# A change to a kernel

A Trainium2 kernel in Tile. Each change is traced through the code before it is run; then its result is given, and at the end why.

## The inputs

From the reference program:

~~~python
D_MODEL = 1024
BATCH = 1
SEQ = 512
DEPTH = 2
CTX_LEN = 256
GRID_W = 64
BRANCH_WIDTH = D_MODEL // 2
N_BRANCHES = 3
RET_HEADS = 4
RET_V_DIM = BRANCH_WIDTH // RET_HEADS
RET_QK_DIM = RET_V_DIM // 2
RET_CHUNK = 128
SGU_WIDTH = BRANCH_WIDTH
SGU_GROUPS = 4
SGU_CHUNK = 128
ATT_HEAD_DIM = 64
ATT_HEADS = BRANCH_WIDTH // ATT_HEAD_DIM
ATT_KV_HEADS = 2
ATT_GROUP = ATT_HEADS // ATT_KV_HEADS
WINDOW = 128
ATT_BLOCK = 128
ROPE_BASE = 10000.0
N_EXPERTS = 16
EXPERT_FF = D_MODEL
CAPACITY_FACTOR = 2
EPS = 1e-6
NEG_INF = -1e30
IN_LAYOUT = (
    ('ret_q', RET_HEADS * RET_QK_DIM),
    ('ret_k', RET_HEADS * RET_QK_DIM),
    ('ret_v', RET_HEADS * RET_V_DIM),
    ('ret_g', RET_HEADS * RET_V_DIM),
    ('sgu_u', SGU_WIDTH),
    ('sgu_v', SGU_WIDTH),
    ('att_q', ATT_HEADS * ATT_HEAD_DIM),
    ('att_k', ATT_KV_HEADS * ATT_HEAD_DIM),
    ('att_v', ATT_KV_HEADS * ATT_HEAD_DIM),
    ('gates', N_BRANCHES * D_MODEL),
)
_drawn_inputs = setup_inputs
def setup_inputs(seed: int = 0) -> dict:
    key = jax.random.key(seed)
    ks = jax.random.split(key, 24)
    f32 = jnp.float32
    D = D_MODEL
    def nrm(k, shape, s):
        return jax.random.normal(k, shape, f32) * s
    hidx = jnp.arange(RET_HEADS, dtype=f32)
    base_logit = jnp.log(jnp.power(2.0, 5.0 + hidx) - 1.0)
    return {
        'x': nrm(ks[0], (BATCH, SEQ, D), 1.0),
        'c': nrm(ks[1], (BATCH, D), 1.0),
        'ctx': nrm(ks[2], (BATCH, CTX_LEN, D), 1.0),
        'c_ctx': nrm(ks[3], (D,), 1.0),
        'w_mod': nrm(ks[4], (DEPTH, D, 6 * D), 0.5 * D ** -0.5),
        'b_mod': nrm(ks[5], (DEPTH, 6 * D), 0.02),
        'norm1_g': 1.0 + nrm(ks[6], (DEPTH, D), 0.02),
        'norm2_g': 1.0 + nrm(ks[7], (DEPTH, D), 0.02),
        'w_in': nrm(ks[8], (DEPTH, D, IN_WIDTH), D ** -0.5),
        'ret_decay_fwd': base_logit + nrm(ks[9], (DEPTH, RET_HEADS), 0.05),
        'ret_decay_bwd': base_logit + nrm(ks[10], (DEPTH, RET_HEADS), 0.05),
        'sgu_w': nrm(ks[11], (DEPTH, SGU_GROUPS, SGU_CHUNK, SGU_CHUNK), SGU_CHUNK ** -0.5),
        'sgu_b': 1.0 + nrm(ks[12], (DEPTH, SGU_GROUPS, SGU_CHUNK), 0.02),
        'q_norm_g': 1.0 + nrm(ks[13], (DEPTH, ATT_HEAD_DIM), 0.02),
        'k_norm_g': 1.0 + nrm(ks[14], (DEPTH, ATT_HEAD_DIM), 0.02),
        'attn_sink': nrm(ks[15], (DEPTH, ATT_HEADS), 0.5),
        'w_branch': nrm(ks[16], (DEPTH, N_BRANCHES, BRANCH_WIDTH, D), BRANCH_WIDTH ** -0.5),
        'w_out': nrm(ks[17], (DEPTH, D, D), D ** -0.5),
        'w_router': nrm(ks[18], (DEPTH, D, N_EXPERTS), D ** -0.5),
        'w_exp_gate': nrm(ks[19], (DEPTH, N_EXPERTS, D, EXPERT_FF), D ** -0.5),
        'w_exp_up': nrm(ks[20], (DEPTH, N_EXPERTS, D, EXPERT_FF), D ** -0.5),
        'w_exp_down': nrm(ks[21], (DEPTH, N_EXPERTS, EXPERT_FF, D), EXPERT_FF ** -0.5),
    }
def setup_inputs(seed=0):
    import zlib
    import numpy as np
    out = dict(_drawn_inputs(seed))
    spreads = {}
    factors = {'norm1_g': 5.653,
     'norm2_g': 5.82,
     'sgu_b': 8.0,
     'q_norm_g': 8.0,
     'k_norm_g': 8.0,
     'attn_sink': 8.0}
    for name, (base, spread) in spreads.items():
        noise = np.random.default_rng([zlib.crc32(name.encode()), seed]).standard_normal(out[name].shape)
        drawn = base * np.exp(spread * noise) if base else spread * noise
        out[name] = jnp.asarray(drawn.astype(out[name].dtype))
    for name, factor in factors.items():
        out[name] = (out[name] * factor).astype(out[name].dtype)
    return out
~~~

## The kernel

This version passes the check below. Parts that the changes do not touch are left out, as marked.

~~~python
from contextlib import ExitStack
import concourse.bass as bass
import concourse.tile as tile
from concourse import mybir
from concourse._compat import with_exitstack
F32 = mybir.dt.float32
F32R = mybir.dt.float32r
BF16 = mybir.dt.bfloat16
I32 = mybir.dt.int32
U32 = mybir.dt.uint32
AF = mybir.ActivationFunctionType
OP = mybir.AluOpType
AX = mybir.AxisListType
PSUM = bass.MemoryType.PSUM
NOSYNC = mybir.DependencyInfo(mybir.DependencyClass.NoSync, mybir.DependencyReason.DATA)
DRAM = bass.MemoryType.DRAM
EPS = 1e-6
C_ID, C_RP, C_RN, C_M0, C_M1, C_COS, C_SIN, C_POS, C_HALF, C_SLOT, C_END = 0, 128, 256, 384, 512, 640, 768, 896, 904, 905, 969
LAT = 4
NT = 6
LEFT, RIGHT = "left", "right"
NU = (24, 23)
SR = (0.12, 0.2)
SR2 = 0.2
BG = 4
AR = (0.17, 0.12)
NW = (3, 5)
HP = 400
HC = -400
# ... lines 30 to 32 left out
SM = 4
RG = [0, 1, 2, 3, 4, 5]
SB = 3
SD = 2
UNITS = [0, 1, 2, 3, 4, 5]
NX = 5
LP = 500
NE = (9, 2), (17, 1)
@with_exitstack
def hybrid_kernel(ctx: ExitStack, tc: tile.TileContext, x, c, cx, c_ctx, w_mod, b_mod, norm1_g, norm2_g, w_in,
# ... lines 43 to 45 left out
    V, S, G, T = nc.vector, nc.scalar, nc.gpsimd, nc.tensor
    dma = nc.sync.dma_start
    def bcast(src, offset, n, parts=128):
        return bass.AP(tensor=src.tensor, offset=src.offset + offset, ap=[[0, parts], [1, n]])
    def pool(name, side):
        return tc.tile_pool(name=name, bufs=1, side=side, reuse_waits="tile")
    const = ctx.enter_context(tc.tile_pool(name="const", bufs=1))
    stat = ctx.enter_context(tc.tile_pool(name="stat", bufs=4))
    dram = ctx.enter_context(tc.tile_pool(name="dram", bufs=1, space=DRAM))
    mods = dram.tile([2, 2, 6144], F32, name="mods")
    hrows = dram.tile([768, 1025], F32, name="hrows")
    xl0 = dram.tile([512, 1024], F32, name="xl0")
    xc0 = dram.tile([256, 1024], F32, name="xc0")
    out_rows = out[0]
    tab = const.tile([128, C_END], F32, name="tab")
# ... lines 61 to 64 left out
    dec = const.tile([128, 2, 8], F32, name="dec")
    sdma(dec[:, 0], bcast(ret_decay_fwd, 0, 8))
    sdma(dec[:, 1], bcast(ret_decay_bwd, 0, 8))
    gains = const.tile([128, 2, 2, 64], F32, name="gains")
    sdma(gains[:, 0].rearrange("p l d -> p (l d)"), bcast(q_norm_g, 0, 128))
    sdma(gains[:, 1].rearrange("p l d -> p (l d)"), bcast(k_norm_g, 0, 128))
    sink = const.tile([128, 16], F32, name="sink")
    sdma(sink, bcast(attn_sink, 0, 16))
    mhalf = const.tile([128, 8], F32, name="mhalf")
    G.memset(mhalf, -0.5)
    cT = const.tile([128, 8, 32], F32, name="cT")
    G.memset(cT, 0.0)
    ngT = const.tile([128, 2, 2, 8], F32, name="ngT")
    ones = const.tile([128, 128], F32, name="ones")
    G.memset(ones, 1.0)
    ones16 = const.tile([128, 128], BF16, name="ones16")
    G.memset(ones16, 1.0)
    upper = const.tile([128, 128], BF16, name="upper")
    V.tensor_scalar(upper, tab[:, C_RP:C_RP + 128], 0.0, None, op0=OP.is_gt)
    lg = const.tile([128, 2, 8], F32, name="lg")
    d1 = const.tile([128, 2, 8], F32, name="d1")
    d2 = const.tile([128, 2, 8], F32, name="d2")
    d3 = const.tile([128, 2, 8], F32, name="d3")
# ... lines 88 to 100 left out
    def rstd_of(ms, n):
        r = stat.tile([128, 8], F32, name="rs_r", bufs=8)
        G.tensor_scalar(r[:, :n], ms, EPS, None, op0=OP.add)
        G.tensor_tensor(r[:, :n], r[:, :n], mhalf[:, :n], op=OP.pow)
        return r[:, :n]
    def stored(t):
        return xl0[t * 128:(t + 1) * 128, :] if t < LAT else xc0[(t - LAT) * 128:(t - LAT + 1) * 128, :]
    feat = [const.tile([128, 4, 2, 8], F32, name=f"feat{l}") for l in range(2)]
    KIND = {0: 0, 1: 1, 3: 2, 4: 3}
    def dense_phase(l):
# ... lines 111 to 119 left out
        up = left.enter_context(pool(f"up{l}", LEFT))
        ps = [None, None, 0, 0]
        def open_psum(name, mm, sm):
            if ps[1] is not None:
                ps[1].close()
            ps[1] = ExitStack()
            ps[0] = ps[1].enter_context(tc.tile_pool(name=f"{name}{l}", bufs=1, space=PSUM, reuse_waits="tile"))
            ps[2:] = mm, sm
        open_psum("pa", 3, 5)
        def u(dt=F32, shape=(128, 512)):
            return up.tile(list(shape), dt, name="u", bufs=NU[l])
        def big():
            return lp.tile([128, 1024], F32, name="big", bufs=4)
        def mm_bank():
            return ps[0].tile([128, 512], F32, name="mm", bufs=ps[2])
        def sm_bank():
            if not ps[3]:
                return mm_bank()
            return ps[0].tile([128, 512], F32, name="sm", bufs=ps[3])
        def split(src, hi, lo):
            S.copy(hi, src)
            V.tensor_tensor(lo, src, hi.bitcast(F32), op=OP.subtract)
        pend = []
        def soon(n, fn, *args):
            pend.append([n, fn, args])
        def later(n, fn, *args):
            soon(8 * n + 7, fn, *args)
        def run_due(everything=False):
            for p in pend:
                p[0] -= 1
            while everything and pend:
                _, fn, args = pend.pop(0)
                fn(*args)
            due = [p for p in pend if p[0] < 0]
            pend[:] = [p for p in pend if p[0] >= 0]
            for _, fn, args in due:
                fn(*args)
        def mod_out(ml, i, hf, bt, rows, pos, n):
# ... lines 158 to 170 left out
            if i > 1:
                for r in rows:
                    for h in hf:
                        p = pos(r, h)
                        c0 = i * 1024 + 512 * h
                        sdma(mods[ml, r:r + 1, c0:c0 + 512], bt[p:p + 1, :])
        def mod_first(wpool):
            for h in range(2):
                mp = mm_bank()
                for kb in range(8):
                    w = wpool.tile([128, 2, 512], F32, name="m", bufs=10)
# ... lines 182 to 197 left out
        def mods_later(items):
            for ml, i in items:
                rows = (0, 1) if ml == 0 or i < 2 else (0,)
                acc = {r: big() for r in rows}
                for kb in range(8):
                    w = big()
                    dma(w, w_mod[ml, kb * 128:(kb + 1) * 128, i * 1024:(i + 1) * 1024])
                    for r in rows:
                        sc = cT[:, kb, r:r + 1]
                        if kb:
                            V.scalar_tensor_tensor(acc[r], w, sc, acc[r], op0=OP.mult, op1=OP.add)
                        else:
                            V.tensor_scalar(acc[r], w, sc, None, op0=OP.mult)
                    yield
                bt = u()
# ... lines 213 to 219 left out
                for r in rows:
                    for h in range(2):
                        j = 32 * (2 * r + h)
                        T.matmul(b[j:j + 32, :], ones[:, 0:32], acc[r][:, 512 * h:512 * h + 512], start=True, stop=True,
                                 tile_position=(0, j))
                V.tensor_tensor(bt[:n], b[:n], bt[:n], op=OP.add)
# ... lines 226 to 231 left out
        def rows_of(t):
            if last:
                return stored(t)
            return x[0, t * 128:(t + 1) * 128, :] if t < LAT else cx[0, (t - LAT) * 128:(t - LAT + 1) * 128, :]
        def rstd_rows(src, scr):
            ms = stat.tile([128, 1], F32, name="ms")
            S.activation(scr, src, AF.Square, scale=1.0 / 32, accum_out=ms)
            return rstd_of(ms, 1)
# ... lines 240 to 242 left out
        def load_x(t):
            xin[t] = big()
            dma(xin[t], rows_of(t))
        def scale_x(t, early=False):
            r = rstd_rows(xin[t], u(BF16, (128, 1024)))
            if early:
                V.tensor_scalar(xin[t], xin[t], r, None, op0=OP.mult)
            else:
                S.activation(xin[t], xin[t], AF.Copy, scale=r)
        def turn_x(t):
            r = t // LAT
            if r not in hs2:
                hs2[r] = [hp.tile([128, 8, 256 if r else 512], F32R, name=f"hT{r}", bufs=2) for _ in range(2)]
            q = slice(128 * (t % LAT), 128 * (t % LAT) + 128)
            hT[t] = [a[:, :, q] for a in hs2[r]]
            xt = xin.pop(t)
# ... lines 259 to 265 left out
        def hsplit(t):
            hi, lo = hT[t]
            r = 0 if t < LAT else 1
            for n in range(2):
                h = u()
                for k in range(4):
                    kb = 4 * n + k
                    ks = slice(128 * k, 128 * k + 128)
                    scl, sh = feat[l][:, 1, r, kb:kb + 1], feat[l][:, 0, r, kb:kb + 1]
                    if n:
# ... lines 276 to 279 left out
        def granule(parts, n=512):
            raw = wp.tile([128, 2, 512], F32, name="raw", bufs=NW[0])[:, :, :n]
            for part, ap in parts:
                dma(raw[part], ap)
            hi = wp.tile([128, 2, 512], F32R, name="whi", bufs=NW[1])[:, :, :n]
            lo = wp.tile([128, 2, 512], F32R, name="wlo", bufs=NW[1])[:, :, :n]
            split(raw, hi, lo)
            return hi, lo
        def load_w(src, n=512):
            return [granule([(slice(0, 128), src[g * 256:(g + 1) * 256, :].rearrange("(k p) f -> p k f", p=128))], n)
                    for g in range(src.shape[0] // 256)]
        steps = [iter(()), 0.0, 0.0]
        attention = [iter(()), 0.0, 0.0]
        def advance(job):
            job[2] += job[1]
            while job[2] >= 1.0:
                job[2] -= 1.0
                next(job[0], None)
        def product(acts, w, n=512):
# ... lines 299 to 310 left out
            return b[:, :n]
        def project(c0, n, ts):
            w = load_w(w_in[l, :, c0:c0 + n], n)
            for t in ts:
                yield t, product(hT[t], w, n)
        def turned(acts, w, i):
            b = mm_bank()
            nb = 2 * len(w)
            m, blocks = (512, (i,)) if i < 4 else (256, (2 * i - 8, 2 * i - 7))
            for j, f in enumerate(blocks):
                o, fs = b[:, m * j:m * j + m], slice(128 * f, 128 * f + 128)
                for kb in range(nb):
                    whi, wlo = w[kb // 2]
# ... lines 324 to 333 left out
        def acts_of(parts):
            return {r: (lambda kb, p=p: [a[:, kb] for a in p]) for r, p in parts.items()}
        units = list(range(4)) if last else UNITS
        hacts = {r: (lambda kb, r=r: [a[:, kb] for a in hs2[r]]) for r in streams}
        def wide(r, dt=F32):
            return up.tile([128, 4, 256 if r else 512], dt, name=f"br{r}", bufs=2 - (last and r))
        if not last:
            cc = u()[0:48, 0:128]
            dma(cc[0:8], c.rearrange("o (k p) -> (o k) p", p=128))
# ... lines 343 to 349 left out
            for t in first[:2]:
                load_x(t)
            with pool("m0", RIGHT) as m0:
                mod_first(m0)
        else:
# ... lines 355 to 358 left out
        for t in first[:2]:
            scale_x(t, True)
            turn_x(t)
        for t in first[2:4]:
# ... lines 363 to 366 left out
        dk = lp.tile([128, 4, 4], F32, name="dk")
        for i, (d, col) in enumerate(((0, 0), (1, 1), (0, 2), (1, 3))):
            V.tensor_scalar(dk[:, i], lg[:, d, 4 * l:4 * l + 4], tab[:, C_POS + col:C_POS + col + 1], None, op0=OP.mult)
        cdx = lp.tile([128, 4], F32, name="cdx")
# ... lines 371 to 384 left out
        def branch_parts(rs=streams):
            return {r: (wide(r, F32R), wide(r, F32R)) for r in rs}
        def to_branch(src, parts, t):
            b = sm_bank()
            for k in range(4):
                T.transpose(b[:, 128 * k:128 * k + 128], src[:, 128 * k:128 * k + 128], ident)
            q = slice(128 * (t % LAT), 128 * (t % LAT) + 128)
            split(b.rearrange("p (k q) -> p k q", k=4), *[a[:, :, q] for a in parts[t // LAT]])
        merged = {}
        def gates(i, n, start=None):
            gt = {}
            c0 = 3328 + i * 1024 + n * 512
            w = load_w(w_in[l, :, c0:c0 + 512])
            for j, k in enumerate(units):
                b = turned(hacts, w, k)
                if j == start:
                    run_due(True)
                    open_psum("pb", 3, 0)
                    attention[:2] = attend_all(), AR[l]
# ... lines 404 to 406 left out
        def merge(i, parts, n, gt, then=None):
# ... lines 408 to 410 left out
            else:
                sv = src.rearrange("(v g d) f -> v d g f", v=2, g=4)
                w = [granule([(slice(64 * v, 64 * v + 64), sv[v][:, 2 * g:2 * g + 2, :]) for v in range(2)])
                     for g in range(2)]
            acts = acts_of(parts)
            for k in units:
# ... lines 417 to 420 left out
                else:
                    V.scalar_tensor_tensor(gt[k], gt[k], 1.0, b, op0=OP.add, op1=OP.mult)
                    (V if then is not None and k == units[-1] else G).tensor_tensor(merged[k, n], merged[k, n], gt[k],
                                                                                   op=OP.add)
                if then is not None:
                    soon(SM, then, k, n)
        qkT, qdT, kd, vr = {}, {}, {}, {}
        qds, vrs = {}, {}
        def place(wides, t):
            r = t // LAT
            if r not in wides:
                wides[r] = wide(r)
            w = wides[r].rearrange("p k q -> p (k q)")
            return w[:, 512 * (t % LAT):512 * (t % LAT) + 512]
# ... lines 435 to 460 left out
        def ret_turn(t, z, qd):
            b1 = sm_bank()
            for i in range(4):
                T.transpose(b1[:, 128 * i:128 * i + 128], z[:, 128 * i:128 * i + 128], ident)
            qkT[t] = u(shape=(128, 4, 128))
            S.copy(qkT[t].rearrange("p a q -> p (a q)"), b1)
            b2 = sm_bank()
            for h in range(4):
                T.transpose(b2[:, 128 * h:128 * h + 128], qd[:, h].rearrange("p a d -> p (a d)"), ident)
            qdT[t] = place(qds, t).rearrange("p (a q) -> p a q", a=4)
            S.copy(qdT[t].rearrange("p a q -> p (a q)"), b2)
# ... lines 472 to 485 left out
        U = {}
        def state(t):
            if t not in st_:
                st_[t] = u(shape=(128, 4, 128))
            return st_[t]
        def step(dst, src, upd, d):
            p = slice(64 * d, 64 * d + 64)
            for h in range(4):
                V.scalar_tensor_tensor(dst[p, h], src[p, h], cdx[p, h:h + 1], upd[p, h], op0=OP.mult, op1=OP.add)
        def update(t):
            b = sm_bank()
            for h in range(4):
                T.matmul(b[:, 128 * h:128 * h + 128], kd[t][:, h].rearrange("p a d -> p (a d)"),
                         vr[t][:, 128 * h:128 * h + 128], start=True, stop=True)
            U[t] = u(shape=(128, 4, 128))
            S.copy(U[t].rearrange("p h e -> p (h e)"), b)
            if t == 5:
                if not last:
                    G.memset(state(4)[0:64], 0.0)
                    G.tensor_copy(state(4)[64:128], U[5][64:128])
# ... lines 506 to 519 left out
        def ret_scores(t):
            ba, bb = sm_bank(), sm_bank()
            for h in range(4):
                p = slice(64 * (h % 2), 64 * (h % 2) + 64)
                T.matmul((bb if h % 2 else ba)[:, 128 * (h // 2):128 * (h // 2) + 128], qkT[t][p, 2 + h // 2, :],
                         qkT[t][p, h // 2, :], start=True, stop=True)
            sT = u(shape=(128, 2, 2, 128))
            dv = dT.rearrange("p (a b) i -> p a b i", b=2)
            for o, b in enumerate((ba, bb)):
                V.tensor_tensor(sT[:, :, o], b[:, 0:256].rearrange("p (a i) -> p a i", a=2), dv[:, :, o], op=OP.mult)
            later(1, ret_out, t, sT)
        def ret_out(t, sT):
            bo = sm_bank()
            for h in range(4):
                T.matmul(bo[:, 128 * h:128 * h + 128], sT[:, h // 2, h % 2, :], vr[t][:, 128 * h:128 * h + 128],
                         start=True, stop=False)
                T.matmul(bo[:, 128 * h:128 * h + 128], qdT[t][:, h, :], st_[t][:, h, :], start=False, stop=True)
            mv = stat.tile([128, 4, 2], F32, name="mv")
            for h in range(4):
                bs = stat.tile([128, 6], F32, name="bs")
# ... lines 540 to 550 left out
            if all(k in ys for k in mine):
                ret.update(branch_parts((r,)))
                for i, k in enumerate(mine):
                    soon(SB + SD * i, to_branch, ys[k], ret, k)
        for t, b in project(1024, 512, RG if not last else toks):
            rg[t] = u()
            S.activation(rg[t], b, AF.Silu)
# ... lines 558 to 575 left out
        for t, b in project(2048, 512, toks):
            g = u()
            S.activation(g, b, AF.Gelu_apprx_tanh)
            bs = stat.tile([128, 6], F32, name="bs")
            mv = stat.tile([128, 4, 2], F32, name="mv")
            V.bn_stats(bs, g)
            V.bn_aggr(mv[:, 0], bs)
            r = rstd_of(mv[:, 0, 1:2], 1)
            V.tensor_scalar(g, g, mv[:, 0, 0:1], r, op0=OP.subtract, op1=OP.mult)
            gv[t] = g
        sgu = branch_parts()
        def mix(k, g):
            bm = sm_bank()
            if k < 4:
                cuts = [(t, k) for t in range(LAT)]
            else:
                cuts = [(t, 2 * k - 8 + j) for j in range(2) for t in (4, 5)]
            for q, (t, f) in enumerate(cuts):
                T.matmul(bm[:, 128 * q:128 * q + 128], gv[t][:, 128 * f:128 * f + 128], wsT[:, f, :], start=True,
                         stop=True)
            for f in sorted({f for _, f in cuts}):
                qs = [q for q, c in enumerate(cuts) if c[1] == f]
                n = len(qs)
                V.tensor_tensor(bm[:, 128 * qs[0]:128 * qs[0] + 128 * n].rearrange("p (q i) -> p q i", q=n),
                                bm[:, 128 * qs[0]:128 * qs[0] + 128 * n].rearrange("p (q i) -> p q i", q=n),
                                sgub[:, f:f + 1, :].to_broadcast([128, n, 128]), op=OP.add)
            V.tensor_tensor(g, g, bm, op=OP.mult)
            ks = slice(k, k + 1) if k < 4 else slice(2 * k - 8, 2 * k - 6)
            split(g.rearrange("p (k q) -> p k q", k=ks.stop - ks.start), *[a[:, ks] for a in sgu[k // 4]])
        w = load_w(w_in[l, :, 1536:2048])
        for k in units:
            g = u()
            S.activation(g, turned(hacts, w, k), AF.Gelu_apprx_tanh)
            later(1, mix, k, g)
        gq = lp.tile([128, 2, 2, 32], F32, name="gq")
        V.tensor_scalar(gq[:, 0], gains[:, 0, l].rearrange("p (a d) -> p a d", a=2), 0.125, None, op0=OP.mult)
        V.tensor_copy(gq[:, 1], gains[:, 1, l].rearrange("p (a d) -> p a d", a=2))
        ra = u(shape=(128, 2, 4, 2, 32))
        rb = u(shape=(128, 2, 4, 2, 32))
        for i in range(2):
            for a in range(2):
                G.tensor_tensor(ra[:, i, :, a], cos, gq[:, i, a:a + 1, :].to_broadcast([128, 4, 32]), op=OP.mult)
                V.scalar_tensor_tensor(rb[:, i, :, a], sin, 1.0 if a else -1.0,
                                       gq[:, i, 1 - a:2 - a, :].to_broadcast([128, 4, 32]), op0=OP.mult, op1=OP.mult)
        kT = lp.tile([128, 768], F32, name="kT")
        av = {}
        qT = {}
        def qk_norm(b, nh, i, t):
            n = nh * 64
            z = u()
            S.copy(z[:, :n], b)
            o = u()
            S.activation(o[:, :n], b, AF.Square, scale=0.125)
            ss = stat.tile([128, 8], F32, name="ssq")
            V.tensor_reduce(ss[:, :nh], o[:, :n].rearrange("p (h d) -> p h d", d=64), axis=AX.X, op=OP.add)
            r = rstd_of(ss[:, :nh], nh)
            zv = z[:, :n].rearrange("p (h d) -> p h d", d=64)
            V.tensor_tensor(zv, zv, r[:, :, None].to_broadcast([128, nh, 64]), op=OP.mult)
            z4 = z[:, :n].rearrange("p (h a d) -> p h a d", a=2, d=32)
            if t < LAT:
                t1 = u(shape=(128, 8, 2, 32))
                t2 = u(shape=(128, 8, 2, 32))
                for a in range(2):
                    V.tensor_tensor(t1[:, :nh, a], z4[:, :, a], ra[:, i, t, a:a + 1, :].to_broadcast([128, nh, 32]),
                                    op=OP.mult)
                    G.tensor_tensor(t2[:, :nh, a], z4[:, :, 1 - a],
                                    rb[:, i, t, a:a + 1, :].to_broadcast([128, nh, 32]), op=OP.mult)
                if nh == 8:
                    ov = o.rearrange("p (g v a d) -> p g v a d", g=4, v=2, a=2)
                    for v in range(2):
                        V.tensor_tensor(ov[:, :, v], t1[:, 4 * v:4 * v + 4], t2[:, 4 * v:4 * v + 4], op=OP.add)
                else:
                    V.tensor_tensor(o[:, :n].rearrange("p (h a d) -> p h a d", a=2, d=32), t1[:, :nh], t2[:, :nh],
                                    op=OP.add)
            else:
                gb = gq[:, i].rearrange("p a d -> p (a d)")[:, None, :]
                if nh == 8:
                    ov = o.rearrange("p (g v d) -> p g v d", g=4, v=2)
                    for v in range(2):
                        V.tensor_tensor(ov[:, :, v], zv[:, 4 * v:4 * v + 4], gb.to_broadcast([128, 4, 64]), op=OP.mult)
                else:
                    V.tensor_tensor(o[:, :n].rearrange("p (h d) -> p h d", d=64), zv, gb.to_broadcast([128, nh, 64]),
                                    op=OP.mult)
            return o
        def k_turn(t, o):
            bt = sm_bank()
            T.transpose(bt[:, 0:128], o[:, 0:128], ident)
            V.tensor_copy(kT[:, 128 * t:128 * t + 128], bt[:, 0:128])
        def q_turn(t, o):
            bt = sm_bank()
            for g in range(4):
                T.transpose(bt[:, 128 * g:128 * g + 128], o[:, 128 * g:128 * g + 128], ident)
            qT[t] = u(shape=(128, 4, 128))
            S.copy(qT[t].rearrange("p g q -> p (g q)"), bt)
        for t, b in project(3072, 256, order):
            av[t] = lp.tile([128, 128], F32, name="av", bufs=6)
            S.copy(av[t], b[:, 128:256])
            later(2, k_turn, t, qk_norm(b[:, 0:128], 2, 1, t))
        for t, b in project(2560, 512, toks):
            later(2, q_turn, t, qk_norm(b, 8, 0, t))
        attT = {}
        bo = {}
        def attend(t, g):
            lat = t < LAT
            blocks = ([j for j in (t - 1, t, t + 1) if 0 <= j < LAT] if lat else []) + [4, 5]
            nl = len(blocks) - 2
            c0 = 512 - 128 * nl
            nb = len(blocks)
            n = 128 * nb
            pe = []
            for v in range(2):
                p = slice(64 * v, 64 * v + 64)
                sc = ps[0].tile([128, 1024], F32, name="sc", bufs=2)
                if nl:
                    T.matmul(sc[:, c0:512], qT[t][p, g, :], kT[p, 128 * blocks[0]:128 * blocks[0] + 128 * nl],
                             start=True, stop=True)
                T.matmul(sc[:, 512:768], qT[t][p, g, :], kT[p, 512:768], start=True, stop=True)
                V.tensor_copy(sc[:, 768:769], sink[:, 8 * l + 4 * v + g:8 * l + 4 * v + g + 1])
                if lat and t > 0:
                    V.tensor_tensor(sc[:, c0:c0 + 128], sc[:, c0:c0 + 128], tab[:, C_M0:C_M0 + 128], op=OP.add)
                if lat and t < LAT - 1:
                    V.tensor_tensor(sc[:, 384:512], sc[:, 384:512], tab[:, C_M1:C_M1 + 128], op=OP.add)
                nm = stat.tile([128, 3], F32, name="nm", bufs=8)
                V.tensor_reduce(nm[:, 0:1], sc[:, c0:769], axis=AX.X, op=OP.max, negate=True)
                e = big()
                S.activation(e[:, :n + 1], sc[:, c0:769], AF.Exp, bias=nm[:, 0:1], accum_out=nm[:, 1:2])
                V.reciprocal(nm[:, 2:3], nm[:, 1:2])
                V.tensor_scalar(e[:, :n], e[:, :n], nm[:, 2:3], None, op0=OP.mult)
                pe.append(e)
            yield
            pT = []
            for j0 in range(0, nb, 2):
                bt = sm_bank()
                m = min(2, nb - j0)
                for j in range(j0, j0 + m):
                    for v in range(2):
                        i = 2 * (j - j0) + v
                        T.transpose(bt[:, 128 * i:128 * i + 128], pe[v][:, 128 * j:128 * j + 128], ident)
                s = u()
                (S.copy if j0 == 2 else V.tensor_copy)(s[:, :256 * m], bt[:, :256 * m])
                pT.append(s)
            yield
            if g == 0:
                bo[t] = ps[0].tile([128, 512], F32, name="bo")
            for j, blk in enumerate(blocks):
                for v in range(2):
                    i = 2 * (j % 2) + v
                    T.matmul(bo[t][64 * v:64 * v + 64, 128 * g:128 * g + 128], av[blk][:, 64 * v:64 * v + 64],
                             pT[j // 2][:, 128 * i:128 * i + 128], start=(j == 0), stop=(j == nb - 1),
                             tile_position=(0, 64 * v))
            if g == 3:
                attT[t] = u()
                S.copy(attT[t], bo[t])
            yield
        def attend_all():
            jobs = [attend(t, g) for t in toks for g in range(4)]
            for i in range(len(jobs) + 2):
                for k in (i - 2, i - 1, i):
                    if 0 <= k < len(jobs):
                        next(jobs[k])
                yield
        gt = gates(1, 0, 2)
        merge(1, sgu, 0, gt)
        gt = gates(1, 1)
        merge(1, sgu, 1, gt)
        for _ in background:
            pass
        if not last:
            steps[:2] = background2, SR2
            background = background2
        gt = gates(2, 0)
        gt2 = gates(2, 1)
        for _ in attention[0]:
            pass
        for _ in background:
            pass
        att = branch_parts()
        for t in toks:
            q = slice(128 * (t % LAT), 128 * (t % LAT) + 128)
            split(attT[t].rearrange("p (k q) -> p k q", k=4), *[a[:, :, q] for a in att[t // LAT]])
        open_psum("pc", 4, 4)
        hs.close()
        mp = right.enter_context(pool(f"mp{l}", RIGHT))
        mT = [[mp.tile([128, 8, 128], F32R, name="mT", bufs=2 * nt) for _ in range(2)] for _ in range(nt)]
        def merged_split(k, n):
            for q in range(4):
                t, f = (q, k) if k < 4 else (4 + q % 2, 2 * k - 8 + q // 2)
                hi, lo = mT[t]
                split(merged[k, n][:, 128 * q:128 * q + 128], hi[:, 4 * n + f], lo[:, 4 * n + f])
        wr = u(shape=(128, 8, 16))
        sdma(wr, w_router[l].rearrange("(k p) e -> p k e", p=128))
        wrs, lsh = {}, {}
        def router_weights():
            for r in streams:
                wrs[r] = const.tile([128, 8, 16], F32, name="wrs", bufs=2)
                V.tensor_tensor(wrs[r], wr, feat[l][:, 3, r, :, None].to_broadcast([128, 8, 16]), op=OP.mult)
                w = u(shape=(128, 8, 16))
                V.tensor_tensor(w, wr, feat[l][:, 2, r, :, None].to_broadcast([128, 8, 16]), op=OP.mult)
                b = sm_bank()
                for k in range(8):
                    T.matmul(b[:, 0:16], ones, w[:, k, :], start=(k == 0), stop=(k == 7))
                lsh[r] = const.tile([128, 16], F32, name="lsh", bufs=2)
                V.tensor_copy(lsh[r], b[:, 0:16])
        later(4, router_weights)
        merge(2, att, 0, gt, merged_split)
        merge(2, att, 1, gt2, merged_split)
        run_due(True)
        left.close()
        cs = ExitStack()
        e0 = cs.enter_context(pool(f"e0{l}", LEFT)) if NE[l][0] else None
        hx = cs.enter_context(pool(f"hx{l}", LEFT))
        left = ExitStack()
        tp = left.enter_context(pool(f"tl{l}", LEFT))
        def v2(name, bufs, shape=(128, 512)):
            return tp.tile(list(shape), F32, name=name, bufs=bufs)
        toks = list(range(nt))
        xs, rs, tails = {}, {}, {}
        if last:
            xrow = [hx.tile([128, 1025], F32, name="xrow", bufs=4) for _ in toks]
        def load_half(t, n):
            if last:
                xs[t, n] = xrow[t][:, 512 * n:512 * n + 512]
                rs[t] = xrow[t][:, 1024:1025]
            else:
                h = v2("xh", NX, (128, 513))
                xs[t, n] = h[:, 0:512]
                tails[t] = h
                rs[t] = h[:, 512:513]
            dma(xs[t, n], rows_of(t)[:, 512 * n:512 * n + 512])
        affT = {r: v2("aff", len(streams), (16, 512)) for r in streams}
        ms = v2("ms", 1, (128, 2 * nt))
        xT = {}
        half_logits = {}
        def square(t, n):
            i = 2 * t + n
            S.activation(tp.tile([128, 512], BF16, name="sq", bufs=2), xs[t, n], AF.Square,
                         scale=1.0 / 32, accum_out=ms[:, i:i + 1])
        def turn_half(t, n):
            b = sm_bank()
            for k in range(4):
                T.transpose(b[:, 128 * k:128 * k + 128], xs[t, n][:, 128 * k:128 * k + 128], ident)
            xT[t] = v2("xT", 3)
            (S.copy if n else V.tensor_copy)(xT[t], b)
        def logits(t, n):
            bl = sm_bank()
            for k in range(4):
                T.matmul(bl[:, 0:16], xT[t][:, 128 * k:128 * k + 128], wrs[0 if t < LAT else 1][:, 4 * n + k, :],
                         start=(k == 0), stop=(k == 3))
            if n:
                return bl[:, 0:16]
            half_logits[t] = v2("hl", nt, (128, 16))
            V.tensor_copy(half_logits[t], bl[:, 0:16])
        def norm2(t):
            r = 0 if t < LAT else 1
            G.tensor_scalar(rs[t], ms[:, 2 * t + 1:2 * t + 2], ms[:, 2 * t:2 * t + 1], EPS, op0=OP.add, op1=OP.add)
            G.tensor_tensor(rs[t], rs[t], mhalf[:, 0:1], op=OP.pow)
            with tc.high_priority(offset=HP if t < LAT else -HC):
                lo = stat.tile([128, 16], F32, name="lo")
                V.tensor_tensor(lo, logits(t, 1), half_logits[t], op=OP.add)
                V.scalar_tensor_tensor(lo, lo, rs[t], lsh[r], op0=OP.mult, op1=OP.add)
                nm = stat.tile([128, 3], F32, name="nm", bufs=8)
                V.tensor_reduce(nm[:, 0:1], lo, axis=AX.X, op=OP.max, negate=True)
                ex = stat.tile([128, 16], F32, name="ex")
                S.activation(ex, lo, AF.Exp, bias=nm[:, 0:1], accum_out=nm[:, 1:2])
                V.reciprocal(nm[:, 2:3], nm[:, 1:2])
                af = ta[:, t, :, 1] if last else stat.tile([128, 16], F32, name="af")
                V.tensor_scalar(af, ex, nm[:, 2:3], None, op0=OP.mult)
            soon(S3, affinities, t, r, af)
            if not last:
                sdma(hrows[t * 128:(t + 1) * 128, 512:1025], tails.pop(t))
        def affinities(t, r, af):
            with tc.high_priority(offset=HP if t < LAT else -HC):
                b = sm_bank()
                T.transpose(b[0:16, 0:128], af, ident)
                V.tensor_copy(affT[r][:, 128 * (t - 4 * r):128 * (t - 4 * r) + 128], b[0:16, 0:128])
            choose_step((0, 4, 5, 4, 4, 0)[t])
        if last:
            ta = hx.tile([128, 4, 16, 2], F32, name="ta")
            G.tensor_copy(ta[:, :, :, 0], tab[:, C_POS + 4:C_POS + 8, None].to_broadcast([128, 4, 16]))
        val = v2("val", 1, (16, 160))
        idx = tp.tile([16, 160], U32, name="idx")
        fidx = v2("fidx", 1, (16, 160))
        def choose(a, c0, n):
            for c in range(c0, c0 + n, 8):
                s = slice(c, c + 8)
                V.max(out=val[:, s], in_=a)
                if not last:
                    V.max_index(out=idx[:, s], in_max=val[:, s], in_values=a)
                V.match_replace(out=a, in_to_replace=val[:, s], in_values=a, imm_value=-1.0)
                yield
        def choose_all():
            yield from choose(affT[0][:, 0:256], 0, 64)
            yield
            yield from choose(affT[0][:, 256:512], 96, 64)
        chosen = choose_all()
        def choose_step(n):
            for _ in range(n):
                next(chosen, None)
        for n in range(2):
            w = load_w(w_out[l, :, 512 * n:512 * n + 512])
            g1 = {}
            for i, t in enumerate(toks):
# ... lines 878 to 885 left out
                b = product(mT[t], w)
                with tc.high_priority(offset=HP if t < LAT else -HC):
                    tm = v2("tm", 2)
                    V.scalar_tensor_tensor(tm, b, 0.5, g1[r], op0=OP.mult, op1=OP.mult)
                    V.tensor_tensor(xs[t, n], xs[t, n], tm, op=OP.add)
                square(t, n)
                half = slice(512 * n, 512 * n + 512)
                sdma(out_rows[t * 128:(t + 1) * 128, half] if last else stored(t)[:, half], xs[t, n])
                if not last and n == 0:
                    sdma(hrows[t * 128:(t + 1) * 128, half], xs[t, n])
                soon(S1, turn_half, t, n)
                soon(S2, norm2, t) if n else soon(S2, logits, t, 0)
        run_due(True)
        right.close()
        if dbg is not None:
            for t in range(nt):
                dma(dbg[f"x1_{l}"][t * 128:(t + 1) * 128, :], out_rows[t * 128:(t + 1) * 128, :] if last else stored(t))
        for _ in chosen:
            pass
        xg0 = None
        if last:
# ... lines 907 to 914 left out
            ge = tp.tile([128, 4, 2, 16], BF16, name="ge")
            for i, op in enumerate((OP.is_gt, OP.is_equal)):
                V.tensor_tensor(ge[:, :, i], ta[:, :, :, 1], lows, op=op)
            before = sm_bank()
            above = sm_bank()
            gf = ge.rearrange("p t i e -> p (t i e)")
            T.matmul(before[:, 0:128], upper, gf, start=True, stop=False)
            for k in range(1, LAT):
                T.matmul(before[:, 32 * k:128], ones16, gf[:, 0:128 - 32 * k], start=False, stop=(k == LAT - 1))
            for t in range(LAT):
                T.matmul(above[:, 0:16], ones16, ge[:, t, 0], start=(t == 0), stop=(t == LAT - 1))
            bv = before[:, 0:128].rearrange("p (t i e) -> p t i e", t=4, i=2)
            sl = [v2("sl", 2, (128, 4, 16)) for _ in range(2)]
            V.scalar_tensor_tensor(sl[0], bv[:, :, 0], -1000.0, ge[:, :, 0], op0=OP.add, op1=OP.mult)
# ... lines 929 to 931 left out
            slot = hx.tile([128, 4, 16], F32, name="slot")
# ... lines 933 to 935 left out
        else:
# ... lines 937 to 944 left out
            xg0 = hx.tile([96, 1025], F32, name="xg0")
            rows = const.tile([96, 16], I32, name="rows")
            rowc = const.tile([32, 16], I32, name="rowc")
# ... lines 948 to 960 left out
            with tc.high_priority(offset=-LP):
                at = const.tile([128, 16], I32, name=f"at{l}")
                wt = const.tile([128, 16], F32, name=f"wt{l}")
# ... lines 964 to 971 left out
                atc = const.tile([64, 16], I32, name="atc")
                wtc = const.tile([128, 8], F32, name="wtc")
# ... lines 974 to 981 left out
                for ee in range(2):
                    p = slice(64 * ee, 64 * ee + 64)
                    V.tensor_copy(wtc[p], b[p, 48:64].rearrange("p (a e) -> p e a", e=2)[:, ee])
        ps[1].close()
        left.close()
        return rows, xg0, at, wt, atc, wtc, cs, e0, hx
    def fetch_rows(dst, at):
        G.indirect_dma_start(out=dst, out_offset=None, in_=hrows,
                             in_offset=bass.IndirectOffsetOnAxis(ap=at, axis=0))
    def moe_phase(l, rows, xg0, at, wt, atc, wtc, cs, e0, hx):
# ... lines 992 to 998 left out
        pp = cs.enter_context(tc.tile_pool(name=f"pe{l}", bufs=1, space=PSUM, reuse_waits="tile"))
        count = [0]
        def granule(src, e, kb):
            p, n = ring[count[0] % len(ring)]
            count[0] += 1
            w = p.tile([128, 1024], F32, name="w", bufs=n)
            dma(w, src[l, e, kb * 128:(kb + 1) * 128, :])
            return w
        def bank(name, bufs):
            return pp.tile([128, 512], F32, name=name, bufs=bufs)
        halves = [d.rearrange("t (n f) -> (t n) f", n=2) for d in ((out_rows,) if last else (xl0, xc0))]
        PARTS = (slice(0, 64),) if last else (slice(0, 64), slice(64, 96))
        NG, ND = (4, 2) if last else (3, 3)
        xTs, xgs, aT = {}, {0: xg0}, {}
        anchor = []
        line = []
        def in_line(i):
            if line:
                tc.add_manual_dep(i.ins, line[0].name, NOSYNC, reason="line")
            line[:] = [i.ins]
            return i
        ats = {e: at[:, e:e + 1] for e in range(16)} if not last else {}
        wts = {e: wt[:, e:e + 1] for e in range(16)} if not last else {}
        def fetch(e):
            if 0 < e < 16 and not last:
                xgs[e] = sp.tile([96, 1025], F32, name="xg", bufs=3)
                fetch_rows(xgs[e], rows[:, e:e + 1])
        def scale_shift(dst, src, r, n=None):
            halves = range(2) if n is None else (n,)
            for j, n in enumerate(halves):
                kbs = slice(4 * n, 4 * n + 4)
                d = dst[:, kbs] if len(halves) > 1 else dst
                f = [feat[l][:, 2 + i, r, kbs, None].to_broadcast([128, 4, d.shape[-1]]) for i in range(2)]
                V.tensor_tensor(d, src[:, j], f[1], op=OP.mult)
                V.tensor_tensor(d, d, f[0], op=OP.add)
        def gather(e, parts):
            if e > 15:
                return
            if e not in xTs:
                xTs[e] = hx.tile([128, 8, ns], F32, name="xT", bufs=2)
            xT = xTs[e]
            if last:
                xrow, slot, ta = rows
                pick = sp.tile([128, 4, 64], F32, name="pick", bufs=2)
# ... lines 1043 to 1050 left out
                xg = sp.tile([128, 512], F32, name="xg", bufs=1)
# ... lines 1052 to 1058 left out
            xg = xgs[e][p0:p1]
            with tc.issue_after(anchor[0]) if anchor else ExitStack():
                S.activation(xg[:, 0:1024], xg[:, 0:1024], AF.Copy, scale=xg[:, 1024:1025])
            for n in range(2):
                b = bank("tp", 2).rearrange("p (k s) -> p k s", k=4)
                for k in range(4):
                    c = slice(512 * n + 128 * k, 512 * n + 128 * k + 128)
                    T.transpose(b[:, k, p0:p1], xg[:, c], ident[p0:p1, p0:p1])
                for p in parts:
                    scale_shift(xT[:, 4 * n:4 * n + 4, p], b[:, None, :, p], p.start // 64, n)
        def places(e):
            _, slot, ta = rows
            b = bank("tp", 2)
            pick = sp.tile([128, 4, 2, 64], F32, name="pick2", bufs=1)
# ... lines 1073 to 1077 left out
            ats[e] = sp.tile([128, 1], I32, name="at", bufs=2)
            V.tensor_scalar(ats[e], b[:, 0:1], 2.0, tab[:, C_HALF:C_HALF + 1], op0=OP.mult, op1=OP.add)
            wts[e] = sp.tile([128, 1], F32, name="wt", bufs=2)
            V.tensor_copy(wts[e], b[:, 1:2])
        def gate_up(e):
            gu = [bank("gu", NG) for _ in range(2 if last else 3)]
            ws = {}
            def mm(r, kb):
                if kb not in ws:
                    ws[kb] = granule(w_exp_gate, e, kb), granule(w_exp_up, e, kb)
                for m in range(2):
# ... lines 1089 to 1097 left out
                return i
            if xgs[0] is not None and e == 0:
                gather(0, PARTS[:1])
                for kb in range(8):
                    i = mm(0, kb)
                with tc.issue_after(i.ins):
                    gather(0, PARTS[1:])
                for kb in range(8):
# ... lines 1106 to 1108 left out
            else:
                fetch(e + 3)
                for k0 in (0, 4):
                    for r in range(len(PARTS)):
                        for kb in range(k0, k0 + 4):
                            if r == 0 and kb == 6:
                                gather(e + 1, PARTS)
                            mm(r, kb)
            del xTs[e]
            a = sp.tile([128, len(PARTS), 512], F32, name="a", bufs=1)
            S.activation(a[:, 0], gu[0], AF.Silu)
            V.tensor_tensor(a[:, 0], gu[1], a[:, 0], op=OP.mult)
            if not last:
                S.activation(a[64:128, 1], gu[2][0:64], AF.Silu)
                V.tensor_tensor(a[64:128, 1], gu[2][64:128], a[64:128, 1], op=OP.mult)
            return a
        def turn(e, a):
            t = aT[e] = sp.tile([128, 8, ns], F32, name="aT", bufs=2 if last else 4)
# ... lines 1127 to 1130 left out
            S.copy(t[:, 4:8, 0:64], b[:, :, 64:128])
            if not last:
                b = bank("tp", 2).rearrange("p (q s) -> p q s", q=4)
                for q in range(4):
                    T.transpose(b[:, q, 0:64], a[64:128, 1, 128 * q:128 * q + 128], ident[64:128, 64:128])
                for n in range(2):
                    i = S.copy(t[:, 4 * n:4 * n + 4, 64:96], b[:, :, 32 * n:32 * n + 32])
                anchor[:] = [i.ins]
        def down(es, part, pd=None):
            banks = range(len(es) + (not last))
            if part == 0:
                pd = [bank("pd", ND) for _ in banks]
            kbs = range(4 * part, 4 * part + 4)
            ws = {}
            def mm(k, kb):
                if kb not in ws:
                    ws[kb] = [granule(w_exp_down, e, kb) for e in es]
                for j in range(2) if k == len(es) else (k,):
                    for n in range(2):
                        r = int(k == len(es))
                        c, w = (64 * j + 32 * n, 32) if r else (64 * n, 64)
                        in_line(T.matmul(pd[k][c:c + w], aT[es[j]][:, kb, PARTS[r]],
                                         ws[kb][j][:, 512 * n:512 * n + 512], start=(kb == 0), stop=(kb == 7),
                                         tile_position=(0, c)))
            def result(k):
                y = sp.tile([128, 512], F32, name="y", bufs=len(banks) + 1)
# ... lines 1157 to 1185 left out
        g2 = sp.tile([128, len(PARTS), 512], F32, name="g2")
        for c in range(2):
            sdma(g2[64 * c:64 * c + 64, 0], bcast(mods, 2 * l * 6144 + 5120 + 512 * c, 512, 64))
        if not last:
            for c in range(4):
                sdma(g2[32 * c:32 * c + 32, 1], bcast(mods, (2 * l + 1) * 6144 + 5120 + 512 * (c % 2), 512, 32))
# ... lines 1192 to 1211 left out
    for l in range(2):
        moe_phase(l, *dense_phase(l))
        if dbg is not None and l == 0:
            dma(dbg["x2_0"][0:512], xl0)
            dma(dbg["x2_0"][512:768], xc0)
# ... lines 1217 to 1241 left out
_INS = ['x', 'c', 'ctx', 'c_ctx', 'w_mod', 'b_mod', 'norm1_g', 'norm2_g', 'w_in', 'ret_decay_fwd', 'ret_decay_bwd',
        'sgu_w', 'sgu_b', 'q_norm_g', 'k_norm_g', 'attn_sink', 'w_branch', 'w_out', 'w_router', 'w_exp_gate',
        'w_exp_up', 'w_exp_down']
_OUTS = [((1, 512, 1024), 'float32')]
def kernel(**inputs):
# ... lines 1247 to 1253 left out
    for name in _INS:
        a = _np.ascontiguousarray(inputs[name])
        arrays[f"in_{name}_dram"] = a
        args.append(nc.dram_tensor(f"in_{name}_dram", a.shape, _mybir.dt.from_np(a.dtype), kind="ExternalInput").ap())
    arrays["in_table_dram"] = _table()
    args.append(nc.dram_tensor("in_table_dram", (128, C_END), _mybir.dt.float32, kind="ExternalInput").ap())
    for i, (shape, dtype) in enumerate(_OUTS):
        dt = _mybir.dt.from_np(_np.dtype(dtype))
        args.append(nc.dram_tensor(f"out_{i}_dram", shape, dt, kind="ExternalOutput").ap())
    with _tile.TileContext(nc) as tc:
        hybrid_kernel(tc, *args)
    r = _run(nc, [arrays], core_ids=[0])
# ... lines 1266 to 1268 left out
~~~

## The check

Each version is built for the chip and then run in the instruction-level simulator with its race detector on. The run must end, and the outputs must be finite and agree with the reference within bounds. A version can fail by a data race, a semaphore race, a deadlock, NaN or inf, wrong values, a read of memory that it has not written, or a refusal by the build. The simulator fills memory that was never written with NaN and refuses most reads of bytes that still belong to an earlier tile. Tile gives a tile its slot at its first write; tiles of one tag take their slots in the order in which the code first writes them, while other ready work may be reordered; a deadlock over slots is found when the kernel is built. The race detector takes semaphore waits and drains, with what follows from them, as order. Queue order serves between TensorE's matmuls and transposes, except in the row-tile case below; on another engine it does not order a compute instruction's write after an earlier compute instruction's read, whatever the distance. It also counts as data races, when nothing orders them, two engines on one PSUM bank and 32-partition quadrant, reads included; two matmuls from different row tiles of one tiling mode into one bank and quadrant; and two Pool instructions in which different Q7 cores both read or both write the same 16 partitions, the cores being counted from each operand's start partition. A wait on an engine's compute instruction covers its earlier compute instructions. Most reads of SBUF or PSUM bytes last written under another tensor's name are refused, padding included.

## Change 1, to the kernel above

~~~diff
--- before.py
+++ after.py
@@ -683,13 +683,20 @@
             nb = len(blocks)
             n = 128 * nb
             pe = []
+            scs = [ps[0].tile([128, 1024], F32, name="sc", bufs=2) for _ in range(2)]
+            cuts = ([(c0, 512, 128 * blocks[0])] if nl else []) + [(512, 768, 512)]
+            before = None
+            for a0, a1, k0 in cuts:
+                for v in (1, 0):
+                    p = slice(64 * v, 64 * v + 64)
+                    i = T.matmul(scs[v][:, a0:a1], qT[t][p, g, :], kT[p, k0:k0 + a1 - a0], start=True, stop=True)
+                    if before is None:
+                        tc.keep_in_program_order(i)
+                    else:
+                        tc.add_manual_dep(i.ins, before.ins.name, NOSYNC, reason="pair")
+                    before = i
             for v in range(2):
-                p = slice(64 * v, 64 * v + 64)
-                sc = ps[0].tile([128, 1024], F32, name="sc", bufs=2)
-                if nl:
-                    T.matmul(sc[:, c0:512], qT[t][p, g, :], kT[p, 128 * blocks[0]:128 * blocks[0] + 128 * nl],
-                             start=True, stop=True)
-                T.matmul(sc[:, 512:768], qT[t][p, g, :], kT[p, 512:768], start=True, stop=True)
+                sc = scs[v]
                 V.tensor_copy(sc[:, 768:769], sink[:, 8 * l + 4 * v + g:8 * l + 4 * v + g + 1])
                 if lat and t > 0:
                     V.tensor_tensor(sc[:, c0:c0 + 128], sc[:, c0:c0 + 128], tab[:, C_M0:C_M0 + 128], op=OP.add)
@@ -730,7 +737,7 @@
         def attend_all():
             jobs = [attend(t, g) for t in toks for g in range(4)]
             for i in range(len(jobs) + 2):
-                for k in (i - 2, i - 1, i):
+                for k in (i, i - 1, i - 2):
                     if 0 <= k < len(jobs):
                         next(jobs[k])
                 yield
~~~

### Trace

1. The diff, hunk by hunk.
 - `scs = [... name="sc", bufs=2 ...]` makes both `sc` tiles ahead of the loop. Each is [128,1024] F32, 4 KiB per partition, two PSUM banks.
 - `cuts` lists the column ranges `(c0,512)` and `(512,768)` with their `kT` start columns.
 - The new matmul loop goes cut by cut, v=1 before v=0. It writes `scs[v]` and reads `qT[t]` and `kT`.
 - `keep_in_program_order` goes on the first matmul of each job, and NOSYNC edges chain the rest.
 - The per-v loop loses its matmuls and takes `sc = scs[v]`.
 - `attend_all` now steps jobs in the order i, i-1, i-2, which touches the tags `big`, `u`, `mm`, `bo` and `sc`.

2. PSUM space. `open_psum("pb", 3, 0)` gives three `mm` banks. `sc` takes 2 × 2 = 4 and `bo` takes 1. The sum is 8 of 8 banks, as before.

3. Indices.
 - t=0: blocks 0,1,4,5, so nl=2 and c0=256. The first cut writes 256:512 from `kT` 0:256.
 - t=1: blocks 0,1,2, so nl=3 and c0=128. The cut writes 128:512 from `kT` 0:384.
 - t=3: blocks 2,3, c0=256, from `kT` 256:512.
 - t=4: nl=0, so only (512,768,512) remains, reading `kT` 512:768.

 These are the removed ranges exactly. The first cut lies in the tile's first bank and the second in its second, each at most 512 columns. `start=True` clears bits in its own bank only.

4. Does anything read a column not yet written? The exp reads `sc[:, c0:769]`. The matmuls write c0:768 and `V.tensor_copy(sc[:, 768:769], ...)` writes the sink column, all under the same tile. The mask adds touch c0:c0+128 and 384:512, both inside matmul output. For t=4, c0=512 and no mask runs. Every read byte has a writer earlier in the code.

5. Can the two row tiles collide? v=0 contracts over partitions 0:64 and v=1 over 64:128, so neighbouring matmuls now come from different row tiles and may overlap. The Trainium skill's PSUM page forbids two row tiles in one bank and quadrant at once. Here v=1 writes `scs[1]` and v=0 writes `scs[0]`, two live tiles in separate banks. Within one v, both cuts use one row tile and different banks.

6. Slot change between jobs. The v=0 exp of job i-1 is coded first, so its slot may free first, and `scs[1]` of job i, first written first, may take it. A row-64 matmul then writes a bank last written by row 0. Tile's release covers all accessors: the new matmul waits for the old exp, which waited for the VectorE writes and the old matmuls. Semaphore waits order the two, so queue order across row tiles is not relied on.

7. Same bank on two engines: VectorE's masks on `scs[0]` may run while TensorE writes `scs[1]`, which lies in other banks. On one tile, the copy into column 768 shares the second bank with the 512:768 matmul, with disjoint bytes. Tile serializes two engines on a bank within a tensor, and the copy is coded after the matmul.

8. The edges. `add_manual_dep(i.ins, before.ins.name, NOSYNC, ...)` has the form of `in_line`, newer instruction first and the older one's name second. The chain for t=1 is v1, v0, v1, v0, all on TensorE. `scs[0]` waits for the second `sc` slot, freed by an exp of job i-1; nothing in that exp depends on job i. No cycle there.

9. Generator stages. At i=0 only job 0 runs stage 1. At i=1: stage 1 of job 1, then stage 2 of job 0. At i=2: stage 1 of job 2, stage 2 of job 1, stage 3 of job 0. With 24 jobs, i=25 runs only stage 3 of job 23. Each job still gets three `next` calls, in stage order.

10. Do the `big` tiles run out? Stage 1 of job i writes two `e` tiles while job i-1 still holds two: four of `bufs=4`. Job i-2's were released by stage 2 in step i-1, earlier in the code. `mods_later` may hold two `acc` tiles as well; then e(i) waits for the stage 2 transposes of job i-1, coded later. Those read only pe(i-1), an `mm` bank and a `u` tile, none made by e(i), so they are ready and may move ahead. No cycle.

11. Does `keep_in_program_order` close one? If a background `w` needs the slots of e(i-1), its `acc` matmul waits for stage 2 of job i-1, which is now coded after the pinned matmul of job i. A pin that stops later TensorE work from passing would complete a ring. The printed code does not show the method doing so, and the background item lists are left out; this stays a residual risk.

12. Do the `u` slots run out? Stage 2 of job i-1 now writes up to three `s` tiles before stage 3 of job i-2 frees its three. For l=0, late in attention: if `gt` and `gt2` hold 12, `qT` plus `attT` 6 and `pT` 3+3, that is 24 against `NU[0]=24`. At g==3, `qT[t]` has no later reader: 12+5+6=23, and `attT[t]` makes 24. A background `bt` may be one more, but if its release needs no attention stage, waiting for it resolves. For l=1: 8+4+6=18 against 23. `merged` has its tiles in left-out lines, so the full total cannot be formed.

13. `bo` has one buffer. Stage 3 stays in job order, so `attT` of t is copied before the g=0 matmul of t+1. That copy's slot need was counted in step 12. `nm` uses two of eight per job, four across two jobs.

14. Weighing. Ranges, bytes and banks agree with the removed code, and reuse is ordered by releases. The riskiest new access is the v=1 matmul into the `sc` slot the other row tile last used; the exp reading `sc[:, c0:769]`, which the slot's release awaits, closes it. The remaining doubt is a slot deadlock at build through the pin or the tight `u` count. The forecast is a pass.

Verdict before the run: it passes the check (chance of passing: 71 in 100).

### Result

The version deadlocked.

~~~text
DeadlockException: Deadlock detected!
Tile br1_5947 (needed by I-5949, InstTensorCopy from kernel.py::140) is waiting for a slot of tag 'br1' (without tag= or offset=, a tile's tag is its name) of pool 'up0' (bufs=2); all of that tag's slots are held by br1_2630, br1_2631.
Tile whi_5031 (needed by I-5033, InstTensorCopy from kernel.py::140) is waiting for a slot of tag 'whi' (without tag= or offset=, a tile's tag is its name) of pool 'wp0' (bufs=5); all of that tag's slots are held by whi_4370, whi_4376, whi_4382, whi_4388, whi_5025.
Tile raw_5381 (needed by I-5382, InstDMACopy from kernel.py::283) is waiting for a slot of tag 'raw' (without tag= or offset=, a tile's tag is its name) of pool 'wp0' (bufs=3); all of that tag's slots are held by raw_5029, raw_5369, raw_5375.
Tile br0_5945 (needed by I-5953, InstTensorCopy from kernel.py::140) is waiting for a slot of tag 'br0' (without tag= or offset=, a tile's tag is its name) of pool 'up0' (bufs=2); all of that tag's slots are held by br0_2628, br0_2629.
Tile u_4825 (needed by I-4826, InstTensorCopy from kernel.py::735) is waiting for a slot of tag 'u' (without tag= or offset=, a tile's tag is its name) of pool 'up0' (bufs=24); all of that tag's slots are held by u_1820, u_1840, u_1871, u_1890, u_1921, u_1948, u_2259, u_2278, u_2297, u_2316, u_2347, u_2378, u_3667, u_3705, u_4051, u_4233, u_4463, u_4526, u_4543, u_4677, u_4757, u_4801, u_4808, u_4813.
Tile mm_4901 (needed by I-4902, InstMatmult from kernel.py::720) is waiting for a slot of tag 'mm' (without tag= or offset=, a tile's tag is its name) of pool 'pb0' (bufs=3); all of that tag's slots are held by mm_4759, mm_4887, mm_4894.
Tile bo_4906 (needed by I-4907, InstMatmult from kernel.py::730) is waiting for a slot of tag 'bo' (without tag= or offset=, a tile's tag is its name) of pool 'pb0' (bufs=1); all of that tag's slots are held by bo_4592.
[cut]
~~~

## Trying a fix

All 24 `u` slots are held while u_4825, the `attT[t]` of the copy I-4826 (line 735), waits. u_4801, u_4808 and u_4813 precede it: the three `s` tiles of the next job's stage 2, put first by `for k in (i, i - 1, i - 2):`. Only that job's stage 3 frees them. It needs bo_4906, and the one `bo` slot stays with bo_4592 until I-4826 has copied it: a ring. The other 21 holders likely include `merged`, whose tiles are made in left-out lines; the message is cut. A repair must code stage 3 of job i-2 before stage 2 of job i-1. Of the two such orders, stage 1 last also codes the transposes that free the older `e` tiles before the next pinned matmul, so that pin cannot hold them back.

~~~diff
--- before.py
+++ after.py
@@ -738,5 +738,5 @@
             jobs = [attend(t, g) for t in toks for g in range(4)]
             for i in range(len(jobs) + 2):
-                for k in (i, i - 1, i - 2):
+                for k in (i - 2, i - 1, i):
                     if 0 <= k < len(jobs):
                         next(jobs[k])
~~~

Stage 3 of job i-2 again writes `attT[t]` before the next job's three `s` tiles, so `u`, `mm`, `bo` and `big` are first written in the order of the passing kernel. PSUM stays at eight banks. What remains new is the matmul pair across row tiles, in separate `sc` tiles, and the pin with its NOSYNC chain, which could still close a ring through left-out background work. Releases order slot reuse, so a pass is likely. Chance of passing: 80 in 100.

The patched version passed the check.

The run confirms that the restored order, which codes stage 3 of job i-2 before stage 2 of job i-1, clears the deadlock, with the pin and the NOSYNC chain in place. It also moves stage 1 back to the end, and no run separates the two moves. The patched version was not run on a chip. The patch cures the fault for the check. It gives up the newest-first stepping and keeps the paired score matmuls. Three orders, not two, put stage 3 of job i-2 before stage 2 of job i-1. No run tested `(i, i - 2, i - 1)` or `(i - 2, i, i - 1)`, so the effect ascribed to the pin is unproven. Nor is a reordering the only possible repair, as "must" had it: with room in SBUF, a tag of its own for `attT` would also keep its slot from waiting behind the `s` tiles. That was not tried.

## Why change 1 failed

The rule that decides the case comes from the check's text: tiles of one tag are first written in the order in which the code writes them. Before the change, `for k in (i - 2, i - 1, i)` let the `attT[t] = u()` of a `g == 3` job ask for its slot before the next token block's `s = u()` copies. That order protected the kernel, which had the same 24 `u` slots and the same single `bo`.

On a chip. The build stops while the instructions are being ordered, so no program exists and nothing reaches a chip.

The trace in hindsight. Step 13 went wrong: "so `attT` of t is copied before the g=0 matmul of t+1." Code order of the copies was taken as enough, and the slot that the copy must first obtain was left to the count of step 12.

Step 12 had noticed that stage 2 of job i-1 now writes `s` tiles first, and reached 24 of 24. It then asked only whether the sum fits and let "a background `bt`" resolve itself, while admitting that the total could not be formed. The printed lines `bo[t] = ps[0].tile([128, 512], F32, name="bo")`, with one buffer, `if g == 3:` with `attT[t] = u()`, and the reversed tuple give the ring that closes as soon as no `u` slot is left for `attT[t]`.

Step 12 also placed the tightest point late in attention. The ids, ten matmul numbers between `u_4813` and `u_4825`, likely place it between two five-block jobs. Step 10's "so they are ready" holds for stage 2 only while an `mm` bank and a `u` slot are free; the message shows both tags full. Step 11's pin is no part of the ring traced above, which the `u` and `bo` slots close. The pass of the patched version alone would not show this, because that version codes the pinned matmul after the other two stages.

To carry over. When a change reorders stages of a software pipeline, check at each hand-over of a single-buffered accumulator whether the tile that evacuates it now asks for its slot after the next group's tiles of the same tag, which cannot be freed until that accumulator is released.
